# A change to a kernel

A Trainium2 kernel in raw Bass. Each change is traced through the code before it is run; then its result is given, and at the end why.

## The inputs

From the reference program:

~~~python
D_MODEL = 1024
BATCH = 1
SEQ = 128
DEPTH = 2
DEC_BATCH = 1
DEC_SEQ = 512
PAST_LEN = 128
GRID_W = 64
POS_BASE = 10000.0
N_EVEN = (DEPTH + 1) // 2
N_ODD = DEPTH // 2
N_DIR = 2
A_HEADS = 12
A_HEAD_DIM = 64
D_A = A_HEADS * A_HEAD_DIM
DECAY_LORA = 64
AAA_LORA = 64
GATE_LORA = 128
B_GROUPS = 4
B_GROUP_DIM = 64
D_B = B_GROUPS * B_GROUP_DIM
D_C = 512
CONV_WIDTH = 31
D_HEADS = 4
D_HEAD_DIM = 128
D_D = D_HEADS * D_HEAD_DIM
CHUNK = 128
N_EXPERTS = 16
D_EXPERT = 1024
EC_FACTOR = 2
RMS_EPS = 1e-6
LN_EPS = 1e-5
GN_EPS = 64e-5
kernel_name = 'hybrid_rwkv7_fnet_conformer_gmlp_ec_moe_diffusion_step'
~~~

The reference program's inputs, by name, type and shape:

~~~text
x_prompt: float32 [1, 128, 1024]
x_sample: float32 [1, 512, 1024]
state_wkv: float32 [1, 1, 2, 12, 64, 64]
c: float32 [1, 1024]
c_ctx: float32 [1024]
mod_w: float32 [2, 1024, 6144]
mod_b: float32 [2, 6144]
norm_mix: float32 [2, 1024]
norm_ffn: float32 [2, 1024]
final_norm: float32 [1024]
ev_w_in: float32 [1, 1024, 2560]
ev_w_out: float32 [1, 1024, 1024]
ev_mu_rkv: float32 [1, 3, 768]
ev_mu_wag: float32 [1, 3, 1024]
ev_w0: float32 [1, 2, 768]
ev_w1: float32 [1, 2, 1024, 64]
ev_w2: float32 [1, 2, 64, 768]
ev_a0: float32 [1, 2, 768]
ev_a1: float32 [1, 2, 1024, 64]
ev_a2: float32 [1, 2, 64, 768]
ev_g1: float32 [1, 1024, 128]
ev_g2: float32 [1, 128, 768]
ev_k_k: float32 [1, 768]
ev_k_a: float32 [1, 768]
ev_r_k: float32 [1, 12, 64]
ev_gn_w: float32 [1, 768]
ev_gn_b: float32 [1, 768]
od_w_in: float32 [1, 1024, 2048]
od_w_out: float32 [1, 1024, 1024]
od_conv_w: float32 [1, 31, 512]
od_conv_b: float32 [1, 512]
od_cln_g: float32 [1, 512]
od_cln_b: float32 [1, 512]
od_vln_g: float32 [1, 512]
od_vln_b: float32 [1, 512]
od_w_s: float32 [1, 4, 128, 128]
od_b_s: float32 [1, 4, 128]
moe_router: float32 [2, 1024, 16]
moe_router_b: float32 [2, 16]
moe_w_gate: float32 [2, 16, 1024, 1024]
moe_w_up: float32 [2, 16, 1024, 1024]
moe_w_down: float32 [2, 16, 1024, 1024]
~~~

## The kernel

This version passes the check below. Parts that the changes do not touch are left out, as marked.

~~~python
from contextlib import ExitStack, contextmanager
import numpy as np
import concourse.bass as bass
from concourse import mybir
ALU = mybir.AluOpType
ACT = mybir.ActivationFunctionType
AX = mybir.AxisListType
F32 = mybir.dt.float32
F32R = mybir.dt.float32r
U8 = mybir.dt.uint8
U32 = mybir.dt.uint32
P = 128
# ... lines 13 to 15 left out
T = NS + NP
# ... lines 17 to 19 left out
HP = 6
# ... lines 21 to 49 left out
def build(nc, t):
    ctx = ExitStack()
    with ctx:
        def sb(name, shape, dt=F32):
            return ctx.enter_context(nc.sbuf_tensor(name, shape, dt))
        lasting, passing = {}, {}
        scope = []
        def sem(name):
            if name.startswith(("slab", "act_done", "dve_done", "pool_done", "sp_done", "pe_done", "swdma")):
                if name not in lasting:
                    lasting[name] = ctx.enter_context(nc.semaphore(name))
                return lasting[name]
            if name not in passing:
                passing[name] = scope[-1].enter_context(nc.semaphore(name))
            return passing[name]
# ... lines 65 to 85 left out
        ps = ctx.enter_context(nc.psum_tensor("ps", [P, 8, 512], F32))
        psf = ps[:, :, :].rearrange("p b n -> p (b n)")
        def pair(q):
            return psf[:, q * 1024:q * 1024 + T]
# ... lines 90 to 109 left out
        def routing_scratch():
            flat = work["lora"][:, :, :].rearrange("p s n -> p (s n)")
# ... lines 112 to 117 left out
        def fold_router(dve, l):
            wr, br, parts, shifted = routing_scratch()
            wg, mean = routing_weights()
# ... lines 121 to 124 left out
            for r in range(2):
                dve.tensor_tensor(wg[:, :, r, 0:E], wr, bcast(gain[:, 2 * l + 1, :, r], 2, E), ALU.mult).then_inc(dve_done, 1)
# ... lines 127 to 131 left out
            pe.matmul(ps[:, 7, 256:256 + 2 * E], ones[:, :], routing_scratch()[3].rearrange("p r e -> p (r e)"), start=True, stop=True).then_inc(sem("bias_summed"), 1)
# ... lines 133 to 135 left out
            dve.wait_ge(sem("bias_summed"), 1).then_inc(sem("bias_summed"), -1)
# ... lines 137 to 151 left out
        def sum_and_route_first(pe):
            wg, mean = routing_weights()
# ... lines 154 to 159 left out
            for r, a, b in SEGS:
                for i in range(4):
                    route_add(pe, i, wg[:, i, r], x[:, i], (a, b), stop=i == 3 and r == 1)
        def sum_and_route_next(pe):
            wg, mean = routing_weights()
# ... lines 165 to 168 left out
            for r, a, b in SEGS:
                for i in range(3):
                    route_add(pe, i, wg[:, 4 + i, r], x[:, 4 + i], (a, b), stop=(i, r) not in ((0, 0), (1, 1), (2, 1)))
        def sum_and_route_last(pe):
            wg, mean = routing_weights()
            pe.wait_ge(sem("xsq_ready"), 1).then_inc(sem("xsq_ready"), -1)
            route_add(pe, 0, wg[:, 7, 0], x[:, 7], (0, NS), stop=True)
            route_add(pe, 3, mean, h[:, 3], (0, NS), stop=True)
            route_add(pe, 1, wg[:, 7, 1], x[:, 7], (NS, T), stop=True)
# ... lines 178 to 183 left out
        def copy_sums(act, q=3):
            act.wait_ge(sem("xsums_ready"), 1).then_inc(sem("xsums_ready"), -1)
            act.activation(h[:, 4], pair(q), ACT.Copy).then_inc(sem("xsums_copied"), 1)
# ... lines 187 to 191 left out
        def keep_busy(pe, bank, n):
            for _ in range(n):
                pe.matmul(ps[:, bank, 0:P], ident, ident, start=True, stop=True)
# ... lines 195 to 217 left out
        act_done, dve_done, pool_done, sp_done = (sem(e + "_done") for e in ("act", "dve", "pool", "sp"))
        @contextmanager
        def mixer_memory(layer):
            with ExitStack() as mem:
                mix = mem.enter_context(nc.sbuf_tensor(f"mix_{layer}", [P, KC, T], F32))
                lora = mem.enter_context(nc.sbuf_tensor(f"lora_{layer}", [P, 3, T], F32))
# ... lines 224 to 226 left out
                area = mem.enter_context(nc.sbuf_tensor(f"wk_{layer}", [P, size], F32))
                work.update(area=area, size=size, mix=mix, lora=lora, tables=tables, m8=m8)
# ... lines 229 to 237 left out
        def expert_memory(layer):
            with ExitStack() as mem:
                def tile(name, shape, dt=F32):
                    work[name] = mem.enter_context(nc.sbuf_tensor(f"{name}_{layer}", shape, dt))
# ... lines 242 to 284 left out
        def norm(l, n, prefetch=None):
            with stage() as block:
# ... lines 287 to 293 left out
                def _(pe):
                    keep_busy(pe, 0, 5)
# ... lines 296 to 352 left out
        def mod_turn(pe, parts, bank=6):
# ... lines 354 to 358 left out
        def copy_rows(act):
            act.wait_ge(sem("rows_ready"), 1).then_inc(sem("rows_ready"), -1)
            act.activation(mod_rows(), psf[:, 6 * 512:8 * 512], ACT.Copy).then_inc(sem("rows_copied"), 1)
        def take_mods(dve, a, b, bank=6):
# ... lines 363 to 376 left out
        def opening():
            mix, lora = work["mix"], work["lora"]
# ... lines 379 to 388 left out
            xm = (lora, cv(3, T))
# ... lines 390 to 396 left out
            with stage() as block:
# ... lines 398 to 511 left out
                def _(act):
# ... lines 513 to 530 left out
                    for m in range(2):
                        act.activation(ufeat[:, m], pair(1 + m), ACT.Copy).then_inc(act_done, 1)
                    act.wait_ge(act_done, 2).then_inc(act_done, -2)
                    act.sem_inc(sem("u_sbuf"), 1)
                    for tt in range(NT):
                        act.wait_ge(sem("utok_ready"), 1).then_inc(sem("utok_ready"), -1)
                        act.activation(utok[:, tt].rearrange("p m k n -> p (m k n)"), ps[:, tt % 2], ACT.Copy).then_inc(sem("utok_copied"), 1)
                    for m in range(2):
                        act.wait_ge(sem("fourier_ready"), 1).then_inc(sem("fourier_ready"), -1)
                        act.activation(mix[:, HP + m], pair(1 + m), ACT.Copy).then_inc(sem("fourier_read"), 1)
                    for s in range(3):
                        act.wait_ge(sem("lora_ready"), 1).then_inc(sem("lora_ready"), -1)
                        act.activation(lora[:, s], pair(s), ACT.Copy if s == 1 else ACT.Tanh, scale=(1.0, 1.0, 0.5)[s]).then_inc(act_done, 1)
                        done(*(("half_sigmoid",) if s == 2 else ()))
                @block.vector
                def _(dve):
                    def done(n=1):
                        dve.wait_ge(dve_done, n).then_inc(dve_done, -n)
                    def prompt(c):
                        dve.wait_ge(sem("scaled_d"), 1).then_inc(sem("scaled_d"), -1)
                        dve.tensor_scalar(h[:, c, NS:T], h[:, c, NS:T], gain[:, 0, c, 1:2], mod[:, 0, 0, c, 1:2], ALU.mult, ALU.add).then_inc(dve_done, 1)
                        done()
                        dve.sem_inc(sem("h_prompt"), 1)
                    def mixed(c):
                        d, hc = dh[:, c % 2], h[:, c]
                        dve.wait_ge(sem("h_mixed"), 1).then_inc(sem("h_mixed"), -1)
                        dve.tensor_tensor(d[:, 1:T - 1], hc[:, 0:T - 2], hc[:, 2:T], ALU.add).then_inc(dve_done, 1)
                        done()
                        dve.tensor_copy(d[:, 0:NS + 1:NS], hc[:, 1:NS + 2:NS]).then_inc(dve_done, 1)
                        dve.tensor_copy(d[:, NS - 1:T:NP], hc[:, NS - 2:T - 1:NP]).then_inc(dve_done, 1)
                        done(2)
                        dve.scalar_tensor_tensor(d, d, 0.5, hc, ALU.mult, ALU.subtract).then_inc(dve_done, 1)
                        done()
                        if c >= 2:
                            dve.wait_ge(sem("xm_used"), 1).then_inc(sem("xm_used"), -1)
                        mu = V("mu_wag").rearrange("p (s c) -> p s c", s=3)
                        for s in range(3):
                            dve.scalar_tensor_tensor(xm[c % 2][:, s], d, mu[:, s, c:c + 1], hc, ALU.mult, ALU.add).then_inc(sem("xm_ready"), 1)
                    dve.memset(mod_wide(), 0.0).then_inc(dve_done, 1)
                    done()
                    dve.wait_ge(sem("th"), 1).then_inc(sem("th"), -1)
                    cond = V("cond").rearrange("p (c r) -> p c r", r=2)
                    dve.scalar_tensor_tensor(th, th, 1.0, cond, ALU.add, ALU.mult).then_inc(dve_done, 1)
                    done()
                    dve.tensor_scalar(mod_wide()[:, :, 30:32], th, 0.5, None, ALU.mult).then_inc(dve_done, 1)
                    done()
                    dve.sem_inc(sem("scond"), 1)
                    token_rates(dve)
                    take_mods(dve, 0, EARLY)
                    take_gain(dve, 0, 0)
                    dve.wait_ge(sem("spread"), 1).then_inc(sem("spread"), -1)
                    for c in range(KC):
                        dve.tensor_tensor(h[:, c, 0:NS], x[:, c, 0:NS], pair(0)[:, 0:NS], ALU.mult).then_inc(sem("scaled"), 1)
                        dve.tensor_tensor(h[:, c, NS:T], x[:, c, NS:T], pair(0)[:, NS:T], ALU.mult).then_inc(sem("scaled_d"), 1)
                        if c:
                            prompt(c - 1)
                    prompt(KC - 1)
                    for c in range(KC):
                        mixed(c)
                    dve.wait_ge(sem("half_sigmoid"), 1).then_inc(sem("half_sigmoid"), -1)
                    dve.tensor_scalar(lora[:, 2], lora[:, 2], 0.5, 0.5, ALU.mult, ALU.add).then_inc(dve_done, 1)
                    done()
        def out_weights():
            late = Carve()(3, KC, 256)
# ... lines 595 to 601 stand in the diff
                mm = pe.matmul(pair(OUT_AT[m])[:, a:b], out_weights()[m // 2][:, c, m % 2 * P:(m % 2 + 1) * P], mix[:, (c + 1) % HP if c < HP else c, a:b], start=first, stop=last)
            return mm
        EARLY_OUT = [c for c in range(KC) if c != HP - 1]
        def even_heads():
            mix, lora, wk = work["mix"], work["lora"], work["area"]
            ca = Carve()
            mat = ca(NT, 2, 2, 4, P)
            xx = ca(NT, 2, 2, 2, HD)
            yw = ca(NT, 2, 2, HD)
            us = Carve(ca.at - NT * 4 * HD)(2, NT, P)
            assert ca.at == PAIR0[0]
            win = ca(KC, 3, P)
            w2 = ca(2, P)
            wg = ca(P)
            hpv = ca(NHPV)
            hv = ca(NHPV + 13)
            warm = ca(1)
            gnv = ca(2)
            ar = ca(2, NT, 2, P)
            nb = ca(2, NT, P)
            kp = ca(2, NT, P)
            tokm = ca(NT, 4, P)
            vtok = ca(NT, P)
            s0 = ca(2, NT, P)
            rs = ca(4, P)
            bon = ca(T)
            lw0 = ca(T)
            rel = ca(2, NT, P + 1)
            eP = ca(2, NT, P + 1)
            eN = rel
            ec = ca(2, NT)
            ctr = ca(NT)
            stin = ca(2, HD)
            sout = ca(2, HD)
            stmp = ca(2, P)
            ecc = ca(2, NT)
            proj, shf, rkv, kk = x[:, 0:2], x[:, 2:4], x[:, 4:7], x[:, 7]
            lw = (lw0, kk)
            icl = (proj[:, 0], shf[:, 0])
            ysb, yc, ysq, root, gate = proj[:, 1], proj[:, 0], lw0, rkv[:, 1], shf[:, 1]
            place = (1, 0, 0)
            HALF_MU, HALF_W0, HALF_A0, HALF_KA, ONE_MU, ONE_KA = 12, 15, 17, 20, 21, 24
            headones = C("headones")
            eye64 = C("eye64")
            tri = C("tri").rearrange("p (z n) -> p z n", z=2)
            lv = work["m8"]
            invT = lambda g, z, hh, lo, hi: xx[lo:hi, g, z, 0, hh]
# ... lines 649 to 668 left out
            with stage() as block:
                @block.sync
                def _(sp):
# ... lines 672 to 680 left out
                    def load_gate(i):
                        sp.dma_start(wg, w2v[bass.ds(i, 1), :, 2].rearrange("a p n -> p (a n)")).then_inc(sem("wg_in"), 16)
# ... lines 683 to 717 left out
                def _(pe):
# ... lines 719 to 727 left out
                    def low_ranks(s, places):
                        for a, b in halves:
                            for z, q in enumerate(places):
                                last = pe.matmul(pair(q)[:, a:b], w2[z * HD:z * HD + HD, s], lora[z * HD:z * HD + HD, s, a:b], start=True, stop=True)
                                if b == T:
                                    last.then_inc(sem("e_ready"), 1)
                    def low_rank(s, z, q):
                        for a, b in halves:
                            last = pe.matmul(pair(q)[:, a:b], w2[z * HD:z * HD + HD, s], lora[z * HD:z * HD + HD, s, a:b], start=True, stop=True)
# ... lines 737 to 777 left out
                    def heads(following):
                        n = 0
                        for tt in range(NT):
# ... lines 781 to 793 left out
                            if tt == 0:
                                pe.wait_ge(sem("gate_read"), 1).then_inc(sem("gate_read"), -1)
# ... lines 796 to 870 left out
                        if following:
# ... lines 872 to 883 left out
                        with pe.Fori(0, LEVELS - 2) as lev:
# ... lines 885 to 893 left out
                            middle(0)
                            take("x_new", 2)
                            take("yw_copied", 1)
                            correct(3)
                            middle(1)
                            take("x_new", 2)
                            take("yw_copied", 1)
                            correct(4)
                            take("yw_copied", 1)
                            middle(2)
                            if following:
                                keys(lev)
                        take("x_new", 4)
                        correct(0, False)
                        take("yw_copied", 1)
                        middle(3)
                        correct(1, False)
                        take("yw_copied", 1)
                        middle(4)
                        take("x_new", 2)
                        correct(2, False)
                        corner_middle(0)
                        take("x_new", 2)
                        take("yw_copied", 1)
                        correct(3, False)
                        corner_middle(1)
                        take("x_new", 2)
                        take("yw_copied", 1)
                        correct(4, False)
                        take("yw_copied", 1)
                        corner_middle(2)
                        take("x_new", 2)
                        take("yw_copied", 1)
                        corner_middle(3)
                        corner(0)
                        corner(1)
                        take("x_new", 2)
                        take("yw_copied", 1)
                        corner_middle(4)
                        corner(2)
                        take("yw_copied", 1)
                        corner(3)
                        take("yw_copied", 1)
                        corner(4)
                        if following:
                            slot_read()
                            low_ranks(0, (2, 1))
                        else:
# ... lines 942 to 947 stand in the diff
                                if following:
                                    ahead(3 * j)
                                pe.wait_ge(sem("r_copied"), 1).then_inc(sem("r_copied"), -1)
                            for q, (z, tt) in enumerate(cells):
                                for hh in range(2):
                                    lo, hi = hh * HD, hh * HD + HD
                                    last = pe.matmul(ps[:, 7, q * P + lo:q * P + hi], mat[:, tt, z, hh, 0], rs[:, q, lo:hi], start=True, stop=True)
                            last.then_inc(sem("u_ready"), 1)
# ... lines 956 to 962 stand in the diff
                            if j == 1:
                                pe.wait_ge(sem("s_read"), 1).then_inc(sem("s_read"), -1)
                            for q, (z, tt) in enumerate(cells):
                                pe.matmul(ps[:, 4, q * P:(q + 1) * P], tokm[:, tt, 2 + z], vtok[:, tt], start=True, stop=False)
# ... lines 967 to 973 stand in the diff
                            for z in range(2):
                                last = pe.matmul(pair(3)[:, tt * P:(tt + 1) * P], s0[:, z, tt], ar[:, z, tt, 1], start=z == 0, stop=False)
                            if following and tt + 1 in QUERY_ENDS[1:]:
                                last.then_inc(sem("ar_read"), 1)
                            for z in range(2):
                                for hh, (lo, hi) in enumerate(HALF):
                                    pe.matmul(pair(3)[lo:hi, tt * P:(tt + 1) * P], us[:, z, tt, lo:hi], mat[:, tt, z, hh, 1], start=False, stop=False)
                            if tt == 0:
                                pe.wait_ge(sem("mat_joined"), 1).then_inc(sem("mat_joined"), -1)
                            for hh, (lo, hi) in enumerate(HALF):
                                last = pe.matmul(pair(3)[lo:hi, tt * P:(tt + 1) * P], vtok[:, tt, lo:hi], mat[:, tt, 0, hh, 3], start=False, stop=True)
                        last.then_inc(sem("y_ready"), 1)
                        if following:
# ... lines 987 to 993 stand in the diff
                            last = pe.matmul(pair(2)[:, a:b], headones, ysb[:, a:b], start=True, stop=True)
# ... lines 995 to 1003 stand in the diff
                    def slabs(a, b):
                        for n in range(a, b):
                            mod_slab(pe, n)
                    pe.wait_ge(sem("slab4"), 64).then_inc(sem("slab4"), -64)
                    project(K, 0, range(KC))
                    low_ranks(0, (1, 2))
                    slabs(18, 19)
                    slot_read(2)
                    low_ranks(1, (0, 1))
                    slabs(19, 20)
                    slot_read()
                    knorm(2)
                    slot_read()
                    project(Q, 0, range(KC))
                    slabs(20, 21)
                    slot_read()
                    project(VV, 1, range(KC))
                    slabs(21, 2 * PARTS)
                    slot_read(3)
                    mod_turn(pe, PARTS - EARLY, 5)
                    for i in range(HP - 1):
                        heads(True)
                    heads(False)
                @block.scalar
                def _(act):
                    def done(*names):
                        act.wait_ge(act_done, 1).then_inc(act_done, -1)
                        for name in names:
                            act.sem_inc(sem(name), 1)
                    def copy_raw(s, q, *names, parts=None):
                        if parts:
                            act.wait_ge(sem("keys_ready"), parts).then_inc(sem("keys_ready"), -parts)
                        else:
                            act.wait_ge(sem("e_ready"), 1).then_inc(sem("e_ready"), -1)
                        if s == VV:
                            act.wait_ge(sem("icl_used"), 1).then_inc(sem("icl_used"), -1)
                        act.activation(proj[:, place[s]], pair(q), ACT.Copy).then_inc(act_done, 1)
                        done("raw_ready", "e_read", *names)
                    def scale_raw(s):
                        act.activation(rkv[:, s], proj[:, place[s]], ACT.Identity, scale=hv[:, ONE_MU + s:ONE_MU + s + 1]).then_inc(act_done, 1)
                        done("raw_scaled")
                    def decay_tanh(z, lw=lw, q=None):
                        if z == 0:
                            act.wait_ge(sem("hv_act"), 1).then_inc(sem("hv_act"), -1)
                        act.wait_ge(sem("e_ready"), 1).then_inc(sem("e_ready"), -1)
                        act.activation(lw[z], pair(1 - z if q is None else q), ACT.Tanh, scale=0.5, bias=hv[:, HALF_W0 + z:HALF_W0 + z + 1]).then_inc(act_done, 1)
                        done("e_read", "lw_ready")
                    def icl_tanh(z, q, *names):
                        act.wait_ge(sem("e_ready"), 1).then_inc(sem("e_ready"), -1)
                        if z == 0:
                            act.wait_ge(sem("k_shifted"), 1).then_inc(sem("k_shifted"), -1)
                        act.activation(icl[z], pair(q), ACT.Tanh, scale=0.5, bias=hv[:, HALF_A0 + z:HALF_A0 + z + 1]).then_inc(act_done, 1)
                        done("e_read", "icl_ready", *names)
                    def rel_done():
                        act.wait_ge(sem("rel_ready"), 1).then_inc(sem("rel_ready"), -1)
                    def exps(z):
                        act.activation(eP[:, z], rel[:, z], ACT.Exp, scale=-EXPH / 2).then_inc(act_done, 1)
                        act.activation(eN[:, z], rel[:, z], ACT.Exp, scale=EXPH / 2).then_inc(act_done, 1)
                        act.wait_ge(act_done, 1).then_inc(act_done, -1)
                        done("exp_ready")
                    def k_squares():
                        act.wait_ge(sem("k_ready"), 1).then_inc(sem("k_ready"), -1)
                        act.activation(kk, rkv[:, K], ACT.Square, scale=hv[:, HPV["k_k"]:HPV["k_k"] + 1]).then_inc(act_done, 1)
                        done("sq_ready")
                    def k_root(q):
                        act.wait_ge(sem("e_ready"), 1).then_inc(sem("e_ready"), -1)
                        act.activation(kk, pair(q), ACT.Sqrt).then_inc(act_done, 1)
                        done("e_read", "knorm_root")
                    def copy_r(j, bank):
                        act.wait_ge(sem("r_ready"), 1).then_inc(sem("r_ready"), -1)
# ... lines 1074 to 1082 stand in the diff
                        act.activation(shf[:, 0], pair(1), ACT.Copy).then_inc(act_done, 1)
                        done("bonus_read", "bonus_copied")
                    def y_root():
                        act.wait_ge(sem("yvar_ready"), 1).then_inc(sem("yvar_ready"), -1)
                        act.activation(root, pair(1), ACT.Sqrt, scale=1.0 / HD, bias=eps[:, 2:3]).then_inc(act_done, 1)
                        done("yroot_ready")
                    def heads(following):
                        for tt in range(NT):
                            act.wait_ge(sem("tok_ready"), 1).then_inc(sem("tok_ready"), -1)
                            act.activation(tokm[:, tt].rearrange("p u n -> p (u n)"), ps[:, tt % 2], ACT.Copy).then_inc(act_done, 1)
                            done("tok_copied")
                            if tt == 3:
                                act.wait_ge(sem("vtok_ready"), 1).then_inc(sem("vtok_ready"), -1)
                                act.activation(vtok.rearrange("p t n -> p (t n)"), pair(1), ACT.Copy).then_inc(act_done, 1)
                                done("vtok_copied")
                        y_root()
                        act.sem_inc(sem("yvar_read"), 1)
                        copy_r(0, 1)
                        for u in range(NZ):
                            g, w = u % NT, 4 * HD if u < NZ - NT else 2 * HD
                            act.wait_ge(sem("yw_ready"), 1).then_inc(sem("yw_ready"), -1)
                            act.activation(yw[:, g].rearrange("p z h n -> p (z h n)")[:, 0:w], (middle_at(g) if u < NZ - NT else ps[:, mbank(g), 0:w]), ACT.Copy).then_inc(sem("yw_copied"), 1)
                            if following and u == NT + 2:
                                act.activation(warm, eps[:, 0:1], ACT.Tanh).then_inc(act_done, 1)
                                done()
                            if u == NZ - NT + 1:
                                act.wait_ge(sem("tail_done"), 1).then_inc(sem("tail_done"), -1)
                                if following:
                                    copy_raw(K, 0, parts=NT)
                        for first, end, bank in CORNERS:
                            n = end - first
                            act.wait_ge(sem("corner_ready"), 1).then_inc(sem("corner_ready"), -1)
                            act.activation(mat[0:HD, first:end, 0, :, 0, HD:P], ps[0:HD, bank, 0:n * P].rearrange("p (t h n) -> p t h n", t=n, h=2), ACT.Copy).then_inc(act_done, 1)
                            act.activation(mat[HD:P, first:end, 1, :, 0, 0:HD], ps[HD:P, bank, 0:n * P].rearrange("p (t h n) -> p t h n", t=n, h=2), ACT.Copy).then_inc(act_done, 1)
                            act.wait_ge(act_done, 1).then_inc(act_done, -1)
                            done("corner_copied")
                        if following:
                            decay_tanh(0, q=2)
                            scale_raw(K)
                        for j, cells in enumerate(steps):
                            if j:
                                copy_r(j, 6)
                            if following and j == ST - 1:
                                act.sem_inc(sem("states_read"), 1)
                            if following and j == 1:
                                rel_done()
                                exps(0)
                                rel_done()
                                k_squares()
                            if following and j == 2:
                                scale_raw(Q)
                            act.wait_ge(sem("u_ready"), 1).then_inc(sem("u_ready"), -1)
                            act.activation(cells_of(usf, j), ps[:, 7, 0:2 * P].rearrange("p (u n) -> p u n", u=2), ACT.Copy).then_inc(act_done, 1)
                            if j == 0:
                                act.activation(us[:, :, ST], ps[:, 7, 2 * P:4 * P].rearrange("p (u n) -> p u n", u=2), ACT.Copy).then_inc(act_done, 1)
                                act.wait_ge(act_done, 1).then_inc(act_done, -1)
                            done("u_copied")
                            if following:
                                if j == 0:
                                    decay_tanh(1, q=1)
                                    icl_tanh(0, 0)
                                    icl_tanh(1, 1)
                                if j == 1:
                                    exps(1)
                                    k_root(1)
                                    copy_raw(Q, 0)
                                if j == ST - 1:
                                    copy_raw(VV, 0, "win_free")
                                    scale_raw(VV)
                        if following:
                            act.wait_ge(sem("r_shifted"), 1).then_inc(sem("r_shifted"), -1)
                        act.wait_ge(sem("y_ready"), 1).then_inc(sem("y_ready"), -1)
# ... lines 1155 to 1164 stand in the diff
                        if not following:
                            y_root()
                    copy_raw(K, 0)
                    decay_tanh(0, q=1)
                    scale_raw(K)
                    decay_tanh(1, (lw0, bon), 2)
                    icl_tanh(0, 0)
                    icl_tanh(1, 1)
                    k_squares()
                    rel_done()
                    exps(0)
                    k_root(2)
                    rel_done()
                    exps(1)
                    copy_raw(Q, 0)
                    scale_raw(Q)
                    copy_raw(VV, 1, "win_free")
                    scale_raw(VV)
                    copy_rows(act)
                    act.wait_ge(sem("r_shifted"), 1).then_inc(sem("r_shifted"), -1)
                    act.wait_ge(sem("ahead_done"), 1).then_inc(sem("ahead_done"), -1)
                    act.sem_inc(sem("gate_read"), 1)
                    act.sem_inc(sem("gate_copied"), 1)
                    copy_bonus()
                    act.activation(ysq, rkv[:, VV], ACT.Square).then_inc(act_done, 1)
                    done("ysq_ready")
                    for i in range(HP - 1):
                        heads(True)
                    heads(False)
                @block.gpsimd
                def _(pool):
                    pool.memset(s0, 0.0).then_inc(pool_done, 1)
                    pool.memset(gnv, 0.0).then_inc(pool_done, 1)
                    pool.wait_ge(pool_done, 2).then_inc(pool_done, -2)
                    pool.sem_inc(sem("s0_zero"), 1)
                    with pool.Fori(0, HP) as i:
                        for s in (K, Q, VV):
                            src, out = proj[:, place[s]], shf[:, place[s]]
                            pool.wait_ge(sem("raw_ready"), 1).then_inc(sem("raw_ready"), -1)
                            pool.tensor_tensor(out[:, 1:T - 1], src[:, 0:T - 2], src[:, 2:T], ALU.add).then_inc(pool_done, 1)
                            pool.wait_ge(pool_done, 1).then_inc(pool_done, -1)
                            pool.tensor_copy(out[:, 0:NS + 1:NS], src[:, 1:NS + 2:NS]).then_inc(pool_done, 1)
                            pool.tensor_copy(out[:, NS - 1:T:NP], src[:, NS - 2:T - 1:NP]).then_inc(pool_done, 1)
                            pool.wait_ge(pool_done, 2).then_inc(pool_done, -2)
                            pool.sem_inc(sem("shf_ready"), 1)
                        pool.wait_ge(sem("invT_free"), 2).then_inc(sem("invT_free"), -2)
                        pool.tensor_copy(xx.rearrange("p g z k h n -> p (g z k h) n"), bcast(eye64, 1, NT * 8)).then_inc(pool_done, 1)
                        pool.wait_ge(pool_done, 1).then_inc(pool_done, -1)
# ... lines 1213 to 1218 left out
                def _(dve):
# ... lines 1220 to 1291 left out
                    def key_queries(following):
                        if following:
# ... lines 1294 to 1297 left out
                    def queries(k, following):
                        a, b = QUERY_ENDS[k], QUERY_ENDS[k + 1]
                        if following:
# ... lines 1301 to 1305 left out
                        if k == len(QUERY_ENDS) - 2:
                            dve.sem_inc(sem("invT_free"), 2 if following else 1)
# ... lines 1308 to 1325 left out
                    def y_gated(slot):
                        dve.wait_ge(sem("gate_copied"), 1).then_inc(sem("gate_copied"), -1)
                        dve.tensor_tensor(mix[:, slot].rearrange("p a n -> p (a n)"), yc, gate, ALU.mult).then_inc(dve_done, 1)
# ... lines 1329 to 1357 left out
                    def heads(i, following):
# ... lines 1359 to 1405 left out
                        if following:
# ... lines 1407 to 1410 left out
                        if following:
# ... lines 1412 to 1415 left out
                        if following:
                            normed_k()
                        advance(2)
                        if following:
# ... lines 1420 to 1429 left out
                        if not following:
                            for k in range(4):
                                y_rate(k)
                            y_scaled()
                            y_shifted()
                            y_gated(slice(0, 1))
                    dve.wait_ge(sem("s0_zero"), 1).then_inc(sem("s0_zero"), -1)
                    vectors()
                    shift(K)
                    decay(0)
                    decay(1, (lw0, bon))
                    key_features(0)
                    key_features(1)
                    normed_k()
                    norm_features(0)
                    norm_features(1)
                    shift(Q)
                    key_queries(False)
                    for k in range(2):
                        queries(k, False)
                    shift(VV)
                    bonus_input()
                    dve.sem_inc(sem("ahead_done"), 1)
                    take_mods(dve, EARLY, PARTS, 5)
                    dve.sem_inc(sem("ymean_read"), 1)
                    for l, n in ((0, 1), (1, 0), (1, 1)):
                        take_gain(dve, l, n)
                    for i in range(HP - 1):
                        heads(i, True)
                    heads(HP - 1, False)
        def out_proj(l):
            with stage() as block:
                @block.sync
                def _(sp):
                    load_router(sp, l)
                    sp.dma_start(x[:, :, :], t["xsave"].rearrange("(c p) n -> p c n", p=P)).then_inc(sem("x_back"), 16)
                    load_raw(sp, l, 0, 0)
                    sp.wait_ge(sem("first_out_used"), 1).then_inc(sem("first_out_used"), -1)
                    for n in range(1, RAW):
                        load_raw(sp, l, 0, n)
                @block.tensor
                def _(pe):
                    for m in range(KC):
                        if m < 2:
                            last = out_chunk(pe, m, HP - 1, False, True)
                        else:
                            if m % 2 == 0:
                                pe.wait_ge(sem(f"slab{m // 2}"), 16).then_inc(sem(f"slab{m // 2}"), -16)
                            if m >= 4:
                                pe.wait_ge(sem("out_read"), 2 if m == 4 else 1).then_inc(sem("out_read"), -2 if m == 4 else -1)
                            if m == 4:
                                sum_router(pe)
                            for c in range(KC):
                                last = out_chunk(pe, m, c, c == 0, c == KC - 1)
                                if m == 2 and c == 0:
                                    last.then_inc(sem("first_out_used"), 1)
                        last.then_inc(sem("out_ready"), 1)
                        if m == KC - 2:
                            sum_and_route_first(pe)
                    sum_and_route_next(pe)
                    pe.wait_ge(sem("out_read"), 3).then_inc(sem("out_read"), -3)
                    sum_and_route_last(pe)
                    turn_route(pe)
                @block.scalar
                def _(act):
                    for m in range(KC):
                        square_x(act, m)
                    copy_sums(act)
                @block.gpsimd
                def _(pool):
                    make_diag(pool, l)
                @block.vector
                def _(dve):
                    fold_router(dve, l)
                    dve.wait_ge(sem("x_back"), 16).then_inc(sem("x_back"), -16)
                    for m in range(KC):
                        if m == 4:
                            keep_route_bias(dve)
                        dve.wait_ge(sem("out_ready"), 1).then_inc(sem("out_ready"), -1)
                        for r, a, b in SEGS:
                            dve.scalar_tensor_tensor(x[:, m, a:b], pair(OUT_AT[m])[:, a:b], mod[:, l, 2, m, r:r + 1], x[:, m, a:b], ALU.mult, ALU.add).then_inc(dve_done, 1)
                        dve.wait_ge(dve_done, 2).then_inc(dve_done, -2)
                        dve.sem_inc(sem("out_read"), 1)
                        dve.sem_inc(sem("x_ready"), 1)
        def load_raw(sp, l, i, n):
            name, ee = (("moe_w_gate", 0), ("moe_w_up", 0), ("moe_w_gate", 1), ("moe_w_up", 1), ("moe_w_down", 0), ("moe_w_down", 1))[n // 2]
            w = t[name][l].rearrange("(q e) (k c p) n -> q e k p c n", e=2, k=2, p=P)
            src = w[i, ee, n % 2] if isinstance(i, int) else w[bass.ds(i, 1), ee, n % 2].rearrange("a p c n -> p (a c) n")
            sp.dma_start(raw[:, slot(l, n)], src).then_inc(sem(f"slab_raw{slot(l, n)}"), 16)
        def fetched_rows():
            return h[:, :, :].rearrange("p c n -> p (c n)")[0:CAP, 2 * D:4 * D].rearrange("p (e n) -> p e n", e=2)
        def fetch_rows(pool, ee, e):
            idx = work["idx"]
            pool.indirect_dma_start(fetched_rows()[:, ee], None, t["hrow"][:, :], bass.IndirectOffsetOnAxis(idx[:, e:e + 1], 0)).then_inc(sem(f"swdma_x{ee}"), 16)
        def routing(l):
            idx, val, pick, hrow = work["idx"], work["val"], work["pick"], work["rows"]
            idx_a, first_wins = work["idx_a"][:, :], work["first_wins"][:, :]
            cv = Carve()
            zero = cv(D)
            aff = cv(NT, E)
            lg = cv(NT, E)
            mx = cv(NT)
            warm = cv(1)
            HALF_N = NS // 2
            left = cv(3, HALF_N, parts=80)
            vi = cv(2, CAPS, parts=80)
            turned_vi = cv(2, CAPS, parts=80)
            m8v = vi[:, 1]
            A, B, PR = slice(0, E), slice(32, 32 + E), slice(64, 64 + E)
            def route_sync(sp):
                sp.dma_start(work["count"][:, :], t["count"]).then_inc(sem("count_in"), 16)
                if l == 1:
                    load_raw(sp, l, 0, RAW - 2)
                for tt in range(NT):
                    sp.wait_ge(sem("hrow_ready"), 2).then_inc(sem("hrow_ready"), -2)
                    sp.dma_start(t["hrow"][tt * P:(tt + 1) * P, :], hrow[:, tt]).then_inc(sem("rows_out"), 16)
            def route_pool(pool):
                pool.memset(left[:, 0], -1.0).then_inc(sem("left_ready"), 1)
                pool.wait_ge(sem("rows_out"), 16 * NT).then_inc(sem("rows_out"), -16 * NT)
                pool.wait_ge(sem("idx_ready"), 1).then_inc(sem("idx_ready"), -1)
                for ee in range(2):
                    fetch_rows(pool, ee, ee)
                pool.memset(zero, 0.0).then_inc(pool_done, 1)
                pool.wait_ge(pool_done, 1).then_inc(pool_done, -1)
                pool.sem_inc(sem("zero_ready"), 1)
            def route_tensor(pe):
                def turn_x(n):
# ... lines 1557 to 1576 left out
                keep_busy(pe, 0, 14)
# ... lines 1578 to 1583 left out
                keep_busy(pe, 0, 26)
            def route_scalar(act):
# ... lines 1586 to 1595 left out
                act.activation(left[B, 0], ps[B, 6, 0:HALF_N], ACT.Copy).then_inc(sem("second_left"), 1)
                for n in range(2 * NT):
                    act.wait_ge(sem("turned"), 1).then_inc(sem("turned"), -1)
                    act.activation(hrow[:, n // 2, 512 * (n % 2):512 * (n % 2) + 512], ps[:, n % 4], ACT.Copy, scale=tokstat[:, 1, n // 2:n // 2 + 1]).then_inc(act_done, 1)
# ... lines 1600 to 1668 left out
        def experts(l):
# ... lines 1670 to 1696 left out
            with stage() as block:
# ... lines 1698 to 1770 left out
                def _(pe):
# ... lines 1772 to 1843 left out
                    keep_busy(pe, 0, 4)
# ... lines 1845 to 1864 left out
                    keep_busy(pe, 2, 9)
# ... lines 1866 to 1869 left out
                def _(act):
                    def take_y(ee):
                        act.wait_ge(sem("y_low"), 1).then_inc(sem("y_low"), -1)
                        act.wait_ge(sem(f"ys{ee}_free_low"), 1).then_inc(sem(f"ys{ee}_free_low"), -1)
                        act.activation(ys[0:CAPS, ee, 0:512], ps[0:CAPS, bank_of(DOWN, ee)], ACT.Copy).then_inc(act_done, 1)
# ... lines 1875 to 1880 left out
                    def copy_hid(ee):
                        act.wait_ge(sem("samples_turned"), 1).then_inc(sem("samples_turned"), -1)
                        act.activation(hid_slots(XS[ee])[0], turned_hid(4 * ee)[0], ACT.Copy).then_inc(sem("hT_ready"), 1)
# ... lines 1884 to 1896 left out
                    act.activation(last_y[0:CAPS, 0:512], ps[0:CAPS, bank_of(DOWN, 1)], ACT.Copy).then_inc(sem("last_low"), 1)
# ... lines 1898 to 1986 left out
        def odd_mixer():
# ... lines 1988 to 2018 left out
            with stage() as block:
# ... lines 2020 to 2031 left out
                def _(pe):
# ... lines 2033 to 2067 left out
                    keep_busy(pe, 0, 5)
# ... lines 2069 to 2156 left out
                def _(act):
# ... lines 2158 to 2213 left out
                    for k, tts in enumerate(((0, 1), (2, 3), (4,))):
                        act.wait_ge(sem("vtok_ready"), 1).then_inc(sem("vtok_ready"), -1)
                        act.activation(vtok[:, tts[0]:tts[-1] + 1], ps[:, 2 * turned(k):2 * turned(k) + len(tts)], ACT.Copy).then_inc(act_done, 1)
# ... lines 2217 to 2391 left out
        both = np.stack([np.cos(a), np.sin(a)], axis=1) / np.sqrt(n * 64.0)
# ... lines 2393 to 2437 left out
~~~

## The check

Each version is built for the chip and then run in the instruction-level simulator with its race detector on. The run must end, and the outputs must be finite and agree with the reference within bounds. A version can fail by a data race, a semaphore race, a deadlock, NaN or inf, wrong values, a read of memory that it has not written, or a refusal by the build. The simulator fills memory that was never written with NaN and refuses most reads of bytes that still belong to an earlier tile. The race detector takes semaphore waits and drains, with what follows from them, as order. Queue order serves between TensorE's matmuls and transposes, except in the row-tile case below; on another engine it does not order a compute instruction's write after an earlier compute instruction's read, whatever the distance. It also counts as data races, when nothing orders them, two engines on one PSUM bank and 32-partition quadrant, reads included; two matmuls from different row tiles of one tiling mode into one bank and quadrant; and two Pool instructions in which different Q7 cores both read or both write the same 16 partitions, the cores being counted from each operand's start partition. A wait on an engine's compute instruction covers its earlier compute instructions. Most reads of SBUF or PSUM bytes last written under another tensor's name are refused, padding included.

## Change 1, to the kernel above

~~~diff
--- before.py
+++ after.py
@@ -595,7 +595,7 @@
             return [Carve(PAIR0[0])(KC, 256)] + [late[:, q] for q in range(3)]
         def load_out(sp, q, w):
             sp.dma_start(out_weights()[q], w[:, q * 256:(q + 1) * 256].rearrange("(c p) n -> p c n", p=P)).then_inc(sem(f"slab{q}"), 16)
-        OUT_AT = (3, 2, 0, 1, 2, 0, 1, 2)
+        OUT_AT = (0, 2, 3, 1, 2, 0, 1, 2)
         def out_chunk(pe, m, c, first, last):
             mix = work["mix"]
             for a, b in ((0, NS), (NS, T)):
@@ -942,6 +942,8 @@
                             keep_busy(pe, 5, 8)
                         pe.wait_ge(sem("corner_copied"), 2).then_inc(sem("corner_copied"), -2)
                         pe.wait_ge(sem("blocks_copied"), 1).then_inc(sem("blocks_copied"), -1)
+                        if not following:
+                            pe.wait_ge(sem("slab0"), 16).then_inc(sem("slab0"), -16)
                         for j, cells in enumerate(steps):
                             if j:
                                 old_state(j, 6)
@@ -956,7 +958,7 @@
                             if following:
                                 ahead(3 * j + 1)
                             if not following:
-                                keep_busy(pe, 5, 3)
+                                out_chunk(pe, 0, EARLY_OUT[2 * j], j == 0, False)
                             pe.wait_ge(sem("u_copied"), 1).then_inc(sem("u_copied"), -1)
                             if j == ST - 1:
                                 break
@@ -967,7 +969,7 @@
                                 last = pe.matmul(ps[:, 4, q * P:(q + 1) * P], tokm[:, tt, z], us[:, z, tt], start=False, stop=True)
                             last.then_inc(sem("s_ready"), 1)
                             if not following:
-                                keep_busy(pe, 5, 5)
+                                out_chunk(pe, 0, EARLY_OUT[2 * j + 1], False, False)
                             if following:
                                 ahead(3 * j + 2)
                         for tt in range(NT):
@@ -987,7 +989,7 @@
                             slot_read()
                         pe.wait_ge(sem("wg_in"), 16).then_inc(sem("wg_in"), -16)
                         for a, b in halves:
-                            last = pe.matmul(pair(0)[:, a:b], wg, lora[:, 2, a:b], start=True, stop=True)
+                            last = pe.matmul(pair(0 if following else 1)[:, a:b], wg, lora[:, 2, a:b], start=True, stop=True)
                         last.then_inc(sem("gate_ready"), 1)
                         pe.wait_ge(sem("y_sbuf"), 1).then_inc(sem("y_sbuf"), -1)
                         for a, b in halves:
@@ -995,9 +997,6 @@
                         last.then_inc(sem("ymean_ready"), 1)
                         if not following:
                             y_variance()
-                            pe.wait_ge(sem("slab0"), 16).then_inc(sem("slab0"), -16)
-                            for c in EARLY_OUT:
-                                out_chunk(pe, 0, c, c == 0, False)
                             pe.wait_ge(sem("ymean_read"), 1).then_inc(sem("ymean_read"), -1)
                             for c in EARLY_OUT:
                                 out_chunk(pe, 1, c, c == 0, False)
@@ -1074,9 +1073,9 @@
                         n = len(steps[j])
                         act.activation(rs[:, 0:n], ps[:, bank, 0:n * P].rearrange("p (u n) -> p u n", u=n), ACT.Copy).then_inc(act_done, 1)
                         done("r_copied")
-                    def copy_gate(*names):
+                    def copy_gate(q, *names):
                         act.wait_ge(sem("gate_ready"), 1).then_inc(sem("gate_ready"), -1)
-                        act.activation(gate, pair(0), ACT.Copy).then_inc(act_done, 1)
+                        act.activation(gate, pair(q), ACT.Copy).then_inc(act_done, 1)
                         done("gate_copied", "wg_free", *names)
                     def copy_bonus():
                         act.wait_ge(sem("bonus_sum"), 1).then_inc(sem("bonus_sum"), -1)
@@ -1155,10 +1154,10 @@
                         act.activation(ysb, pair(3), ACT.Copy).then_inc(act_done, 1)
                         done("y_sbuf", *(() if following else ("mat_free",)))
                         if following:
-                            copy_gate("gate_read")
+                            copy_gate(0, "gate_read")
                             copy_bonus()
                         else:
-                            copy_gate()
+                            copy_gate(1)
                         act.wait_ge(sem("yc_ready"), 1).then_inc(sem("yc_ready"), -1)
                         act.activation(ysq, yc, ACT.Square).then_inc(act_done, 1)
                         done("ysq_ready")
~~~

### Trace

1. The diff, hunk by hunk.
- `OUT_AT` becomes `(0, 2, 3, 1, 2, 0, 1, 2)`. Output block m=0 moves from pair(3) to pair(0), and m=2 moves from pair(0) to pair(3).
- The last head (`not following`) waits on `slab0` before the state loop.
- `keep_busy(pe, 5, 3)` becomes `out_chunk(pe, 0, EARLY_OUT[2 * j], j == 0, False)`.
- `keep_busy(pe, 5, 5)` becomes `out_chunk(pe, 0, EARLY_OUT[2 * j + 1], False, False)`.
- The last head's gate product goes to pair(1) instead of pair(0).
- The old `slab0` wait and the m=0 loop after `y_variance()` are removed.
- `copy_gate` takes a pair number q.
- Its two calls pass 0 (following) and 1 (last head).

2. Geometry. `pair(q)` starts at column q*1024 and is T long. With NT = 5 chunks of 128, T = 640, NS = 512 and NP = 128. Pair 0 is bank 0 plus columns 0:128 of bank 1; pair 1 is banks 2 and 3; pair 2 is banks 4 and 5; pair 3 is bank 6 plus columns 0:128 of bank 7.

3. Chunk count. `us[:, :, ST]` is the fifth chunk, so ST = 4. `EARLY_OUT` is [0,1,2,3,4,6,7], seven entries. The first call runs at j = 0,1,2,3 with indices 0,2,4,6. The second runs only before the `break` at j = 3, so j = 0,1,2 with indices 1,3,5. All seven are issued once, the first with start=True. The remaining c = 5 is `out_chunk(pe, m, HP - 1, False, True)` in `out_proj`. The count closes.

4. Does another start=True in banks 0 or 1 clear the open m=0 group? In the last head the later products go to bank 7 (u), bank 4 (s), bank 6 (`old_state(j, 6)`), pair 3 (y), pair 1 (gate) and pair 2 (`headones`). `y_root` reads pair(1), so the variance stands there. Had the gate stayed in pair(0), its start=True would have cleared the bits; the move to pair(1) prevents that.

5. Are there pending readers of banks 0 and 1 when the first chunk is written? ACT reads bank 1 in `copy_r(0, 1)` and the token copies in `ps[:, tt % 2]`. Both precede the corner copies on ACT, and each `corner_copied` follows a wait on `act_done`. PE waits `corner_copied` 2, which covers earlier ACT work. DVE's reads of the inverse products are taken through `x_new`, and `blocks_copied` is also waited. The bank choices in the unseen helpers are not printed; nothing printed conflicts.

6. Are the mix slots ready? Chunks c = 0..4 read slots 1..5, and slot 5 (head 4) is read at j = 2. It is written during `heads(5)` by `y_gated`, whose call is left out. `yc` is `proj[:, 0]`, and in following heads `copy_raw(K, 0)` overwrites it right after ACT waits `tail_done`. So `tail_done` must come after `y_gated` has read `yc`. ACT waits for it in the last head too, before the corner copies, so `corner_copied` carries the order to PE. Slots 6 and 7 come from the opening stage. No printed line contradicts this.

7. Is the weight there? `out_weights()[0]` is `Carve(PAIR0[0])(KC, 256)`, 2048 elements inside `win` (3072). `win_free` is given in `heads(4)` by `copy_raw(VV, 0, "win_free")`, before the last head. The `load_out` call is left out, so whether SP can issue it before the state loop cannot be read. The three later slabs lie over `mat` and match the name `mat_free`, while slab 0 does not overlap `mat`. A cycle is possible only through unseen lines. The removed wait is replaced by exactly one wait, so the count is level.

8. Gate in pair(1). The product goes to banks 2 and 3, then `copy_gate(1)` reads `pair(1)`. Next on those banks is `y_variance()`. Its input `ysq` is signalled by `ysq_ready`, which ACT raises after `copy_gate`'s completed wait. A variance that waits for its input is ordered after the gate read; its own body is left out. `ysb` is copied from pair(3) before `y_sbuf`, which PE waits, so pair(3) is free at the start of `out_proj`.

9. `out_proj` with the new map. PE: m=0 finishes in pair 0, m=1 in pair 2, m=2 in pair 3 (banks 6 and 7), m=3 in pair 1. Pair 3 has no pending reader at m=2 after step 8. Reuse: m=4 on pair 2 needs m=1 read, and `out_read` 2 gives that. m=5 on pair 0 needs m=0, with three reads waited in total. m=6 on pair 1 needs m=3, with four reads. m=7 on pair 2 needs m=4, with five reads. Reuse by output blocks closes.

10. What else touches pair 3 inside this stage? At m == 4, after the wait for two reads, PE runs `sum_router(pe)`, whose product is `pe.matmul(ps[:, 7, 256:256 + 2 * E], ones[:, :], ..., start=True, stop=True)`. That is bank 7, all partitions. In the old map m=0 used bank 7, and the wait for `out_read` 2 covered the DVE reads of m=0 and m=1. Now bank 7 holds m=2, columns 0:128.

11. Is DVE's read of m=2 ordered before that matmul? DVE runs `x[:, 2, NS:T]` from `pair(OUT_AT[2])[:, 512:640]`, that is bank 7, after the third `out_ready`. It raises the third `out_read` only after that read. PE takes two at m=4 and the third at m=5, after `sum_router`. At m=4 the counter proves only m=0 and m=1 were read. So the matmul may be writing bank 7 while DVE reads it.

12. Could a left-out wait in `sum_router` cover it? Its input `routing_scratch()[3]` is prepared in `fold_router`, which DVE runs before the m loop, so waiting for that says nothing about m=2. DVE's next meeting with it is `keep_route_bias` at its own m == 4, waiting `bias_summed`. That orders the matmul before m=4's DVE work, not after m=2's read. In the other direction, the matmul is not ordered before DVE m=2 either.

13. The columns are disjoint, but that does not help. As the Trainium skill's PSUM page states, TensorE writing and VectorE reading one bank × quadrant collide even at disjoint columns, and the guard must be by bank × quadrant. The check counts the same.

14. Later uses of pair 3: `sum_and_route_first` comes after m=6, where four reads are waited, so m=2 is read by then.

15. Weighing. The state-loop work, chunk count, group bits and gate move hold as far as printed; the `slab0` load's place is an unseen risk of a hang. The fault that printed lines establish is the unordered pair of step 11: PE's bias matmul on bank 7 against DVE's read of m=2 in bank 7, because m=2 inherited pair(3) while the wait still covers only m=0 and m=1. The forecast is a data race in the form of a PSUM bank conflict.

Verdict before the run: it fails with a data race (chance of passing: 7 in 100).

### Result

The version failed with a data race.

~~~text
PsumBankConflict: PSUM bank conflict (core 0): PE WRITE(ps) and the earlier DVE READ(ps) both use PSUM bank 7, partitions 0-31, and nothing orders them: the earlier instruction is DVE instruction #1112 and engine PE is only synchronized with DVE instructions through #1110.
Prior Instruction I-8648 : DVE TensorScalarPtr out=[dt.float32@x_set+1792:[[5120, 128], [1, 128]]] in=[dt.float32@ps_set+3584:[[4096, 128], [1, 128]], dt.float32@mod_set+37:[[192, 128], [1, 1]], dt.float32@x_set+1792:[[5120, 128], [1, 128]]] op0=AluOpType.mult reverse0=False op1=AluOpType.add reverse1=False apply_transpose=False is_tensor_scalar_addr=False is_scalar_tensor_tensor=True is_tensor_tensor_scan=False negate_second_output=False  update:S[dve_done]++1
Current Instruction I-8481 :  PE Matmult out=[dt.float32@ps_set+3840:[[4096, 128], [1, 32]]] in=[dt.float32@lora_0_set+512:[[1920, 128], [1, 32]], dt.float32@ones_set:[[128, 128], [1, 128]]] start_tensor_calc=True stop_tensor_calc=True tile_size=(128, 128) tile_position=(0, 0)  update:S[bias_summed]++1
~~~

## Trying a fix

Steps 10 and 11 found it: 3584 and 1792 in the prior instruction are bank 7's start and `x[:, 2, NS:T]`; 3840 in the current one is bank 7, column 256. The third `out_read` must precede `sum_router`; `m == 5` already waits for it, so counts stay.

~~~diff
--- before.py
+++ after.py
@@ -1477,5 +1477,5 @@
                             if m >= 4:
                                 pe.wait_ge(sem("out_read"), 2 if m == 4 else 1).then_inc(sem("out_read"), -2 if m == 4 else -1)
-                            if m == 4:
+                            if m == 5:
                                 sum_router(pe)
                             for c in range(KC):
~~~

At `m == 5` PE has taken three `out_read`, so DVE's read of m=2 in bank 7 is over before the bias matmul. DVE raises the third before it waits for `bias_summed` at its own m=4, so no cycle arises, and the semaphore totals stay level. The main risk is layer 1: `odd_mixer` likely shares `OUT_AT` in lines left out, and pair 0 may be busy there when block 0 starts. Chance of passing: 69 in 100.

The patched version passed the check.

The run confirms the order: one changed condition puts `sum_router` behind the third `out_read`, with every count unchanged. This cures the fault and keeps the whole change. PE's bias product now comes after PE's m=4 chunks, and DVE still waits for it at its own m=4. The forecast's worry about `odd_mixer` was a guess at left-out lines; the passing run met no such fault.

## Why change 1 failed

The rule is bank × quadrant, from the Trainium skill's PSUM page and the check. Before the change the first two `out_read` counts happened to cover the only output block yet in bank 7, m=0. A chip would be at risk too: the page measures TensorE write against VectorE read there as `PSUM_COLLISION`, disjoint columns included, when the two overlap in time, and says that colliding readers mostly get wrong data. No chip run is shown.

The trace in hindsight. Steps 10 and 11 decided it; step 12 closed the escape through `bias_summed`, and step 13 the disjoint columns. Steps 5, 6, 7 and 8 leaned on left-out lines: unseen bank helpers, the `y_gated` and `load_out` calls, and the body of `y_variance`. The patched version keeps those edits and passed, which settles these doubts for the simulator, the possible `slab0` hang included. The trace named no second fault, and the run showed none.

To carry over. When a change permutes which PSUM pair each output block uses, recheck every other user of those banks, such as a small matmul at a fixed bank. Count which block's read its semaphore wait now proves, by bank and quadrant rather than by column.
